# A change to a kernel

A Trainium2 kernel in raw Bass. Each change is traced through the code before it is run; then its result is given, and at the end why.

## The inputs

From the reference program:

~~~python
D_MODEL = 1024
BATCH = 1
SEQ = 256
DEPTH = 2
DEC_BATCH = 8
DEC_SEQ = 1
PAST_LEN = 2048
PAGE_SIZE = 128
SSD_HEADS = 16
SSD_HEAD_DIM = 64
SSD_INNER = SSD_HEADS * SSD_HEAD_DIM
SSD_GROUPS = 2
SSD_STATE = 128
SSD_CONV_DIM = SSD_INNER + 2 * SSD_GROUPS * SSD_STATE
CONV_WIDTH = 4
CHUNK = 128
LRU_HEADS = 16
LRU_BLOCK = 64
LRU_WIDTH = LRU_HEADS * LRU_BLOCK
LRU_C = 8.0
MIX_WIDTH = SSD_INNER + LRU_WIDTH
IN_WIDTH = SSD_INNER + SSD_CONV_DIM + SSD_HEADS + 2 * LRU_WIDTH
D_FF = 2816
N_EXPERTS = 8
TOP_K = 2
D_FF_EXPERT = 3584
N_DENSE = (DEPTH + 1) // 2
N_MOE = DEPTH // 2
EPS = 1e-6
kernel_name = "hymba_ssd_rglru_moe_step"
~~~

The reference program's inputs, by name, type and shape:

~~~text
x_prompt: float32 [1, 256, 1024]
x_sample: float32 [8, 1, 1024]
state_ssd: float32 [2, 8, 16, 64, 128]
state_ssd_conv: float32 [2, 8, 3, 1536]
state_lru: float32 [2, 8, 1024]
state_lru_conv: float32 [2, 8, 3, 1024]
ln_mix: float32 [2, 1024]
w_in: float32 [2, 1024, 4624]
ssd_conv_w: float32 [2, 4, 1536]
ssd_conv_b: float32 [2, 1536]
ssd_dt_bias: float32 [2, 16]
ssd_A_log: float32 [2, 16]
ssd_D: float32 [2, 16]
ssd_norm: float32 [2, 1024]
lru_conv_w: float32 [2, 4, 1024]
lru_conv_b: float32 [2, 1024]
lru_w_a: float32 [2, 16, 64, 64]
lru_b_a: float32 [2, 1024]
lru_w_x: float32 [2, 16, 64, 64]
lru_b_x: float32 [2, 1024]
lru_lambda: float32 [2, 1024]
lru_norm: float32 [2, 1024]
w_out: float32 [2, 2048, 1024]
ln_ffn: float32 [2, 1024]
ffn_w_gate: float32 [1, 1024, 2816]
ffn_w_up: float32 [1, 1024, 2816]
ffn_w_down: float32 [1, 2816, 1024]
moe_w_router: float32 [1, 1024, 8]
moe_w_gate: float32 [1, 8, 1024, 3584]
moe_w_up: float32 [1, 8, 1024, 3584]
moe_w_down: float32 [1, 8, 3584, 1024]
ln_final: float32 [1024]
~~~

## The kernel

This version passes the check below. Parts that the changes do not touch are left out, as marked.

~~~python
from contextlib import ExitStack
import concourse.bass as bass
from concourse import mybir
P = 128
F32 = mybir.dt.float32
F32R = mybir.dt.float32r
I32 = mybir.dt.int32
ALU = mybir.AluOpType
ACT = mybir.ActivationFunctionType
AX = mybir.AxisListType
LAYERS = 2
D = 1024
KD = D // P
TP, NB = 256, 8
T = TP + NB
Q = 128
NC = TP // Q
HEADS, HD, GROUPS, NS = 16, 64, 2, 128
CW = 4
XBC = 1536 // P
XT = 1024 // P
IN_W = 4624
COL_Z, COL_XBC, COL_DT, COL_XL, COL_GATE = 0, 1024, 2560, 2576, 3600
FF = 2816
FT = FF // P
NE, FE = 8, 3584
STEPS = FE // 512
EPS = 1e-6
LRU_C = 8.0
BIG = 1e30
TINY = 1e-30
RING = 6
UNIT = 2048
SPLITS = 3
SLOTS = P
SCATTERS = 7
PAR_LOADS = 2 * 17
SP, PE, ACTE, DVE = (mybir.EngineType.SP, mybir.EngineType.PE, mybir.EngineType.Activation, mybir.EngineType.DVE)
PASSES = 3
JOBS = NE * PASSES
PA = dict(ln_mix=0, conv_w=8, conv_b=56, ssd_norm=68, lru_norm=76, ln_ffn=84, b_a=92, b_x=100, lam=108)
PA_ROWS = 116
PB = dict(lconv_w=0, lconv_b=32, h0=40)
PB_ROWS = 104
PCOLS = PA_ROWS + PB_ROWS + 3 * 96 + 2 * 96
class BankPlan:
    def __init__(self):
        self.count = [0] * 8
        self.where = {}
    def add(self, bank, *name):
        assert name not in self.where, name
        self.where[name] = (bank, self.count[bank])
        self.count[bank] += 1
BA, BB, BN, Q0, Q1, Q2, Q3, Q4 = range(8)
SCAL_TILE = 4
XL_FIRST = 3
SAM_AT_Z = (1, 3, 5, 7)
SAM_AT_GATE = (1, 3)
DECAY_AT_Z = (2, 4, 6, 8)
DECAY_AT_GATE = (2, 4)
STATE_AT_Z = (3, 5, 7, 8)
def plan_fills():
    pl = BankPlan()
    tiles = [0]
    def tile(*name):
        pl.add((BA, BB)[tiles[0] % 2], *name)
        tiles[0] += 1
    samples = [0] * LAYERS
    def sample(l):
        pl.add((BN, Q0)[samples[l] % 2], "sam", l, samples[l])
        samples[l] += 1
# ... lines 72 to 75 left out
    for l in range(LAYERS):
# ... lines 77 to 90 left out
            for g in range(GROUPS):
                pl.add(Q1 + 2 * c + g, "state", l, c, g)
        for i in range(5):
            pl.add((Q1, Q2, Q3, Q4, BN)[i], "rows", l, i)
        for i in range(2):
            pl.add((BN, Q0)[i], "final", l, i)
        for m in range(XT):
            tile("z", l, m)
            pl.add(Q1 + m % 4, "cum", l, m)
            if m in SAM_AT_Z:
                sample(l)
        for m in range(XT):
            tile("ga", l, m)
            tile("gx", l, m)
        for i in range(2):
            sample(l)
        for g in range(GROUPS):
            tile("inter", l, g)
        for c in range(NC):
            for g in range(GROUPS):
                pl.add(Q1 + 2 * c + g, "intra", l, c, g)
        for m in range(XT):
            tile("gate", l, m)
            if m in SAM_AT_GATE:
                sample(l)
        for i in range(4):
            pl.add(Q1 + i, "yT", l, i)
        for g in range(GROUPS):
            pl.add((BN, Q0)[g], "ssd_norm", l, g)
        pl.add(Q1, "lru_norm", l)
        for i in range(2):
            pl.add(Q2 + i, "hrows", l, i)
# ... lines 123 to 140 left out
PLAN, TILES = plan_fills()
def dense_units():
    units = []
    def proj(kind, w, l, col, m_tiles, k_parts, last):
        for m in range(0, m_tiles, 2):
            for k0, kn in k_parts:
                units.append((w, l, k0, kn, col + m * P, last(m + 1)))
    for l in range(LAYERS):
        whole = [(0, KD)]
        for kind, col, n in (("xbc", COL_XBC, XBC), ("xl", COL_XL, XT), ("z", COL_Z, XT), ("gate", COL_GATE, XT)):
# ... lines 151 to 158 left out
UNITS = dense_units()
def expert_stream():
    out = []
    for s in range(STEPS + 1):
        if s < STEPS:
            out += [("g", s, 0), ("g", s, 1), ("u", s, 0), ("u", s, 1)]
        if s > 0:
            out += [("d", s - 1, 0), ("d", s - 1, 1)]
    return out
STREAM = expert_stream()
PER_JOB = len(STREAM)
assert PER_JOB % RING == 0 and PER_JOB % SPLITS == 0
def unit_of(kind, l, m):
    last = {"fg": ("fg", m | 1), "fu": ("fu", m | 1), "fd": ("fd", m | 1)}.get(kind, (kind, l, m | 1))
    return [i for i, u in enumerate(UNITS) if u[5] == last]
def trunk(nc, a, o):
    with ExitStack() as ctx:
        def sb(name, shape, dt=F32):
            return ctx.enter_context(nc.sbuf_tensor(name, shape, dt))
        def sem(name):
            return ctx.enter_context(nc.semaphore(name))
        bank = [ctx.enter_context(nc.psum_tensor(f"bank{i}", [P, 512], F32)) for i in range(8)]
# ... lines 181 to 185 left out
        before = sb("before", [P, P])
# ... lines 187 to 197 left out
        decay8 = sb("decay8", [P, LAYERS, XT])
        ndecay8 = sb("ndecay8", [P, LAYERS, XT])
        w_dt = sb("w_dt", [P, KD, HEADS])
        wring = sb("wring", [P, RING, UNIT])
        rs = sb("rs", [P, 3, T])
# ... lines 203 to 205 left out
        DT, DTA, CUM, DEC, WDEC = 4, 5, 0, 1, 2
# ... lines 207 to 209 left out
        ecum = sb("ecum", [P, HEADS])
# ... lines 211 to 217 left out
        arena = mixer_ctx.enter_context(nc.sbuf_tensor("arena", [P, 27200], F32))
        hn = mixer_ctx.enter_context(nc.sbuf_tensor("hn", [P, KD, T], F32))
        gate_w = mixer_ctx.enter_context(nc.sbuf_tensor("gate_w", [P, 2, XT, P], F32))
        xT = mixer_ctx.enter_context(nc.sbuf_tensor("xT", [P, KD, T], F32))
        at = [0]
        space = [arena]
        def carve(*shape):
            n = 1
            for s in shape:
                n *= s
            ap = space[0][:, at[0]:at[0] + n]
            at[0] += n
            names = "abcd"[:len(shape)]
            if len(shape) == 1:
                return ap
            return ap.rearrange(f"p ({' '.join(names)}) -> p {' '.join(names)}",
                                **{k: s for k, s in zip(names, shape)})
# ... lines 235 to 237 left out
        seg = carve(HEADS, NC, Q)
        xc = carve(XBC, T)
# ... lines 240 to 242 left out
        ig = carve(XT, T)
# ... lines 244 to 246 left out
        xlc = carve(XT, T)
        ysz = carve(XT, T)
        ygl_at = at[0]
        ht0 = carve(HEADS * HD)
# ... lines 251 to 253 left out
        ygl = carve(XT, T)
        dtx = carve(NC, HEADS, HD)
# ... lines 256 to 259 left out
        ytok = carve(NC, HEADS, HD)
        r_at = at[0]
        rg = carve(XT, T)
# ... lines 263 to 266 left out
        th = carve(XT, T)
# ... lines 268 to 315 left out
        evac = [sem(f"evac{i}") for i in range(8)]
# ... lines 317 to 322 left out
        gatew_landed = sem("gatew_landed")
# ... lines 324 to 332 left out
        conv_ready = sem("conv_ready")
# ... lines 334 to 343 left out
        ecum_ready = sem("ecum_ready")
# ... lines 345 to 349 left out
        seg_done = sem("seg_done")
        ytok_ready = sem("ytok_ready")
        gates_ready = sem("gates_ready")
        lru_exp = sem("lru_exp")
        mult_arg = sem("mult_arg")
        mult_ready = sem("mult_ready")
# ... lines 356 to 365 left out
        final_out = sem("final_out")
        rows_out = sem("rows_out")
# ... lines 368 to 398 left out
        def par_rows(i):
            return (PA_ROWS, PB_ROWS, 96, 96, 96, 96, 96)[i % 7]
        def st_view(t, l, b):
            return t[l, b].rearrange("(m h) p n -> (h p) m n", h=2)
        def fill(*name):
            return PLAN.where[name]
# ... lines 405 to 409 left out
        def col(l, table, name, i=0):
            base = 0 if table is PA else PA_ROWS
            c = base + table[name] + i
            return par[:, l, c:c + 1]
        def ssd_state_cols(l, k):
            c0 = PA_ROWS + PB_ROWS
            return par[:, l, c0:c0 + 288].rearrange("p (b k m) -> p k m b", b=NB, k=3)[:, k]
        def lru_state_cols(l, k):
            c0 = PA_ROWS + PB_ROWS + 288
            return par[:, l, c0:c0 + 192].rearrange("p (b k m) -> p k m b", b=NB, k=3)[:, k]
        moe0 = PLAN.count
        G_BANK, U_BANK, T_BANK, S_BANK = BA, BB, BN, Q0
        Y_BANKS, X_BANKS = (Q1, Q2), (Q3, Q4)
        block = ctx.enter_context(nc.Block())
        def slot_of_unit(i):
            return (i - len(UNITS)) % RING
# ... lines 426 to 431 left out
            def rows(view, tile, r0, n):
                nonlocal np_loads
                eng.dma_start(par_in[r0:r0 + n, tile, :], view).then_inc(par_landed, 16)
                np_loads += 1
# ... lines 436 to 462 left out
            def load(slot, view, e, k0, kn, c, cn):
                dst = wring[:, slot, :].rearrange("p (k n) -> p k n", k=kn)
                src = view[bass.ds(e, 1), :, k0:k0 + kn, c:c + cn].rearrange("a p k n -> p (a k) n")
                sp.dma_start(dst, src).then_inc(w_landed[slot], 16)
            def job(e, j, first):
                for p, (mat, s, h) in enumerate(STREAM):
                    if first and p < RING:
                        b, n = fill(*UNITS[len(UNITS) - RING + p][5])
                        sp.wait_ge(full[b], n + 1)
                    else:
                        sp.wait_ge(lo_ready, j * PER_JOB + p - RING + 1)
                    if mat == "d":
                        load(p % RING, ed, e, 4 * s + 2 * h, 2, 0, D)
                    else:
                        load(p % RING, eg if mat == "g" else eu, e, 4 * h, 4, 512 * s, 512)
# ... lines 478 to 514 left out
            def load_states(l, b):
                pool.dma_start(states[:, b % 2, :, :], st_view(a["state_ssd"], l, b)
                               ).then_inc(st_landed[b % 2], 16)
# ... lines 518 to 593 left out
        def _(pe):
            def begin(*name):
                b, n = fill(*name)
                if n:
                    pe.wait_ge(evac[b], n)
                return bank[b]
            def done(ins, *name):
                ins.then_inc(full[fill(*name)[0]], 1)
            def evacuated(*name):
                b, n = fill(*name)
                pe.wait_ge(evac[b], n + 1)
            def mm(out, lhsT, rhs, start=True, stop=True):
                return nc.tensor.matmul(out, lhsT, rhs, start=start, stop=stop)
            def flip(out, in_):
                k = in_.shape[0]
                return nc.tensor.transpose(out, in_, ident[0:k, 0:k])
            def unit_landed(i):
                s = slot_of_unit(i)
                before_it = sum(slot_of_unit(x) == s for x in range(i))
                pe.wait_ge(w_landed[s], 16 * (before_it + 1))
            def project(name, l, m, kind, rhs, k_tiles, rhs_ready=None):
                out = begin(*name)
                k = 0
                for i in unit_of(kind, l, m):
                    kn = UNITS[i][3]
                    unit_landed(i)
                    w = wring[:, slot_of_unit(i), 0:kn * 256].rearrange("p (k n) -> p k n", k=kn)
                    for kk in range(kn):
                        if rhs_ready:
                            rhs_ready(k)
                        ins = mm(out[:, 0:T], w[:, kk, (m % 2) * P:(m % 2) * P + P], rhs(k),
                                 start=k == 0, stop=k == k_tiles - 1)
                        k += 1
                assert k == k_tiles
                done(ins, *name)
            def spread_sample(l, b):
                out = begin("sam", l, b)
                for i in range(4):
                    ins = mm(out[:, i * P:(i + 1) * P], xc[:, XT + i, TP + b:TP + b + 1].to_broadcast([P, P]),
                             ident[:, :])
                done(ins, "sam", l, b)
            def mean_square(name, weight, squares, ready):
                out = begin(*name)
                for i, s in enumerate(squares):
                    ready(i)
                    ins = mm(out[:, 0:T], weight, s, start=i == 0, stop=i == len(squares) - 1)
                done(ins, *name)
# ... lines 641 to 655 left out
            for l in range(LAYERS):
                mean_square(("ln_mix", l), mean_d[:, :], [sq[:, m] for m in range(KD)],
                            lambda i: pe.wait_ge(sq_ready, 16 * l + i + 1))
                def normed(first, base):
                    return (lambda k: pe.wait_ge(hn_ready, base + k + 1)) if first else None
                for m in range(XBC):
                    project(("xbc", l, m), l, m, "xbc", lambda k: hn[:, k], KD, normed(m == 0, 16 * l))
# ... lines 663 to 715 left out
                for i in range(2):
                    out = begin("final", l, i)
                    evacuated("state", l, 1, i)
                    for q in range(4):
                        ins = flip(out[:, q * P:(q + 1) * P], htf[:, (4 * i + q) * P:(4 * i + q + 1) * P])
                    done(ins, "final", l, i)
                for m in range(XT):
                    project(("z", l, m), l, m, "z", lambda k: hn[:, k], KD)
                    out = begin("cum", l, m)
                    for i in range(2):
                        h = 2 * m + i
                        ins = mm(out[:, i * TP:(i + 1) * TP], ident[0:HEADS, h:h + 1].to_broadcast([HEADS, P]),
                                 dts[:, CUM, 0:TP])
                    done(ins, "cum", l, m)
                    if m in SAM_AT_Z:
                        spread_sample(l, SAM_AT_Z.index(m))
                pe.wait_ge(conv_ready, 22 * l + 22)
                pe.wait_ge(gatew_landed, 64 * (l + 1))
                for m in range(XT):
                    for i, kind in enumerate(("ga", "gx")):
                        out = begin(kind, l, m)
                        done(mm(out[:, 0:T], gate_w[:, i, m, :], xlc[:, m, :]), kind, l, m)
                for b in (4, 5):
                    spread_sample(l, b)
                for g in range(GROUPS):
                    out = begin("inter", l, g)
                    done(mm(out[:, :], xc[:, XT + 2 + g, Q:2 * Q], ht0[:, 512 * g:512 * g + 512]), "inter", l, g)
                for c in range(NC):
                    for g in range(GROUPS):
                        out = begin("intra", l, c, g)
                        pe.wait_ge(seg_done, 8 * l + 4 * g + 4)
                        for i in range(8):
                            h = 8 * g + i
                            ins = mm(out[:, i * HD:(i + 1) * HD], seg[:, h, c, :], dtx[:, c, h, :])
                        done(ins, "intra", l, c, g)
                for m in range(XT):
                    project(("gate", l, m), l, m, "gate", lambda k: hn[:, k], KD)
                    if m in SAM_AT_GATE:
                        spread_sample(l, 6 + SAM_AT_GATE.index(m))
                for c in range(NC):
                    for g in range(GROUPS):
                        evacuated("intra", l, c, g)
                for i in range(4):
                    out = begin("yT", l, i)
                    for mm_ in range(2):
# ... lines 761 to 764 left out
                for g in range(GROUPS):
                    mean_square(("ssd_norm", l, g), mean_g[:, :], [xc[:, 4 * g + i] for i in range(4)],
                                lambda i: pe.wait_ge(ysq_ready, l + 1))
                mean_square(("lru_norm", l), mean_d[:, :], [rg[:, m] for m in range(XT)],
                            lambda i: pe.wait_ge(lsq_ready, l + 1))
                for i in range(2):
                    out = begin("hrows", l, i)
# ... lines 772 to 774 left out
                for m in range(KD):
                    project(("out", l, m), l, m, "out",
                            lambda k: ysz[:, k] if k < XT else ygl[:, k - XT], 2 * XT,
                            (lambda k: pe.wait_ge(mix_ready, 16 * l + k + 1)) if m == 0 else None)
                mean_square(("ln_ffn", l), mean_d[:, :], [sq[:, m] for m in range(KD)],
                            lambda i: pe.wait_ge(sq_ready, 16 * l + 8 + i + 1))
                if l == 0:
                    for m in range(FT):
# ... lines 783 to 812 left out
            def gather(bank_ready, filled):
                for i in range(2):
                    out = bank_ready(i)
                    for q in range(4):
                        d0 = (4 * i + q) * P
                        for t in range(3):
                            n = P if t < 2 else NB
                            ins = mm(out[:, q * P:(q + 1) * P], hntok[0:n, t, d0:d0 + P], sel_m[0:n, t, :],
                                     start=t == 0, stop=t == 2)
                    filled(ins, i)
# ... lines 823 to 827 left out
            def product(out, a_hi, a_lo, slot, cols, start, stop):
                for i, (x, w) in enumerate(((a_hi, w_hi), (a_lo, w_hi), (a_hi, w_lo))):
                    ins = mm(out, x, w[:, slot, cols], start=start and i == 0, stop=stop and i == 2)
                return ins
            def gate_or_up(b, j, p, n):
                pe.wait_ge(evac[b], moe0[b] + n)
                for h in range(2):
                    pe.wait_ge(lo_ready, j * PER_JOB + p + h + 1)
                    for k in range(4):
                        c = slice(k * P, (k + 1) * P)
                        ins = product(bank[b][:, :], xg_hi[:, h, c], xg_lo[:, h, c], (p + h) % SPLITS,
                                      slice(512 * k, 512 * k + 512), h == 0 and k == 0, h == 1 and k == 3)
                    ins.then_inc(split_used if h == 0 else full[b], 1)
            def transposes(s, n):
                pe.wait_ge(evac[U_BANK], moe0[U_BANK] + n + 1)
                pe.wait_ge(evac[T_BANK], moe0[T_BANK] + n)
                for i in range(4):
                    ins = flip(bank[T_BANK][:, i * P:(i + 1) * P], act_h[:, s % 2, i * P:(i + 1) * P])
                ins.then_inc(full[T_BANK], 1)
            def down(s, j, p, n):
                pe.wait_ge(evac[T_BANK], moe0[T_BANK] + n + 1)
                for k in range(4):
                    if k % 2 == 0:
# ... lines 851 to 859 left out
            def scatter(p, n):
                t, h = p // 2, p % 2
                rows = P if t < 2 else NB
                pe.wait_ge(evac[S_BANK], moe0[S_BANK] + n)
                mm(bank[S_BANK][0:rows, :], sct[:, t, 0:rows], ysb[:, 512 * h:512 * h + 512]
                   ).then_inc(full[S_BANK], 1)
            def job(j):
# ... lines 867 to 882 left out
                def ready(i):
                    b = X_BANKS[i]
                    pe.wait_ge(evac[b], moe0[b] + j)
                    return bank[b]
                gather(ready, lambda ins, i: ins.then_inc(full[X_BANKS[i]], 1))
                pe.wait_ge(selg_ready, j + 1)
                pe.wait_ge(evac[S_BANK], moe0[S_BANK] + j * SCATTERS + 6)
                for t in range(3):
                    n = P if t < 2 else NB
# ... lines 892 to 908 left out
        def _(act):
            def filled(*name):
                b, n = fill(*name)
                act.wait_ge(full[b], n + 1)
                return bank[b]
            def evacd(ins, *name):
                ins.then_inc(evac[fill(*name)[0]], 1)
            def evacuated(*name):
                b, n = fill(*name)
                act.wait_ge(evac[b], n + 1)
            def f(out, in_, fn=ACT.Copy, **kw):
                return nc.scalar.activation(out, in_, fn, **kw)
            def rms(name, i):
                out = filled(*name)
                evacd(f(rs[:, i, :], out[:, 0:T], ACT.Sqrt, bias=eps[:, :]), *name)
            def start_sample(l, b):
                if 8 * l + b >= 2:
                    act.wait_ge(prod_ready, 8 * l + b - 1)
                evacd(f(sam_bc[:, b % 2, :], filled("sam", l, b)[:, :]), "sam", l, b)
                act.wait_ge(st_landed[b % 2], 16 * (4 * l + b // 2 + 1))
                for mt in range(XT):
                    v = states[:, b % 2, mt, :]
                    ins = f(v, v, scale=hexp[:, mt, b:b + 1])
                ins.then_inc(sdecay_ready, 1)
# ... lines 933 to 937 left out
            for l in range(LAYERS):
                rms(("ln_mix", l), 0)
                if l == 0:
                    act.wait_ge(heads_landed, 64)
                    f(a_neg[:, :], a_neg[:, :], ACT.Exp).then_inc(lam_step, 1)
                    act.wait_ge(lam_step, 2)
                    f(lam_t[:, 1], lam_t[:, 0], ACT.Exp).then_inc(lam_step, 1)
                    act.wait_ge(lam_step, 4)
                    f(lam_t[:, 3], lam_t[:, 2], ACT.Ln).then_inc(lam_step, 1)
                for m in range(XBC + 1):
                    if m < XBC:
                        evacd(f(raw[:, m, 3:], filled("xbc", l, m)[:, 0:T]), "xbc", l, m)
                    if m > 0:
                        act.wait_ge(conv_ready, 22 * l + m)
                        f(xc[:, m - 1, 0:TP], xc[:, m - 1, 0:TP], ACT.Silu).then_inc(xc_ready, 1)
                act.wait_ge(conv_ready, 22 * l + 13)
                f(xc[:, :, TP:T], xc[:, :, TP:T], ACT.Silu).then_inc(xc_ready, 1)
                act.wait_ge(dt_arg, l + 1)
                f(dts[:, 1, :], dts[:, 1, :], ACT.Exp).then_inc(dt_exp, 1)
                act.wait_ge(dt_w, l + 1)
                f(dts[:, 3, :], dts[:, 2, :], ACT.Ln).then_inc(dt_ln, 1)
# ... lines 959 to 964 left out
                f(sdt[:, 0:NB], dts[:, DTA, TP:T], ACT.Exp)
                f(dts[:, 3, 0:1], dts[:, CUM, TP - 1:TP], ACT.Exp).then_inc(dec_ready, 1)
                for m in range(XL_FIRST, XT):
                    evacd(f(xlraw[:, m, 3:], filled("xl", l, m)[:, 0:T]), "xl", l, m)
                evacuated("scal", l)
                f(ecum[:, :], tok[:, 4, :], ACT.Exp).then_inc(ecum_ready, 1)
                evacd(f(btok.rearrange("p c g n -> p (c g n)"), filled("btok", l)[:, :]), "btok", l)
                for g in range(GROUPS):
# ... lines 973 to 980 left out
                for m in range(XT + 1):
                    if m < XT:
                        evacd(f(ysz[:, m, :], filled("z", l, m)[:, 0:T]), "z", l, m)
                    if m > 0:
                        evacuated("cum", l, m - 1)
                        f(seg[:, 2 * m - 2:2 * m], seg[:, 2 * m - 2:2 * m], ACT.Exp).then_inc(segexp_ready, 1)
                    if m in DECAY_AT_Z:
                        start_sample(l, DECAY_AT_Z.index(m))
                act.wait_ge(rows_out, 64 * (l + 1))
                act.wait_ge(final_out, 16 * (l + 1))
                for m in range(XT):
                    evacd(f(rg[:, m, :], filled("ga", l, m)[:, 0:T], ACT.Sigmoid, bias=col(l, PA, "b_a", m)), "ga", l, m)
                    evacd(f(ig[:, m, :], filled("gx", l, m)[:, 0:T], ACT.Sigmoid, bias=col(l, PA, "b_x", m)), "gx", l, m)
                for g in range(GROUPS):
                    evacd(f(ytok[:, 0, 8 * g:8 * g + 8, :].rearrange("p h d -> p (h d)"), filled("intra", l, 0, g)[:, :]),
                          "intra", l, 0, g)
                b, n = fill("gx", l, XT - 1)
                act.wait_ge(evac[b], n + 1)
                b, n = fill("ga", l, XT - 1)
                act.wait_ge(evac[b], n + 1)
                for m in range(XT):
                    f(th[:, m, :], rg[:, m, :], ACT.Tanh, scale=ndecay8[:, l, m:m + 1])
                for m in range(XT):
                    ins = f(rg[:, m, :], rg[:, m, :], ACT.Exp, scale=decay8[:, l, m:m + 1])
                ins.then_inc(lru_exp, 1)
                start_sample(l, 4)
                act.wait_ge(mult_arg, l + 1)
                f(th[:, :, :], th[:, :, :], ACT.Sqrt).then_inc(mult_ready, 1)
                start_sample(l, 5)
                for i in range(2):
                    evacuated("z", l, XT - 1 - i)
                f(ysz[:, :, :], ysz[:, :, :], ACT.Silu).then_inc(z_ready, 1)
                for m in range(XT):
                    evacd(f(ygl[:, m, :], filled("gate", l, m)[:, 0:T], ACT.Gelu_apprx_tanh), "gate", l, m)
                    if m in DECAY_AT_GATE:
                        start_sample(l, 6 + DECAY_AT_GATE.index(m))
                act.wait_ge(yssd_ready, l + 1)
                f(xc[:, 0:XT, :], ysz[:, :, :], ACT.Square).then_inc(ysq_ready, 1)
                act.wait_ge(ylru_ready, l + 1)
                f(rg[:, :, :], ygl[:, :, :], ACT.Square).then_inc(lsq_ready, 1)
                for g in range(GROUPS):
                    rms(("ssd_norm", l, g), g)
# ... lines 1023 to 1036 left out
            def high_part(i):
                return f(xg_hi[:, i], bank[X_BANKS[i]][:, :]).then_inc(xg_hi_ready, 1)
# ... lines 1039 to 1042 left out
            act.wait_ge(max_ready, 1)
            f(ex[:, :, :], ex[:, :, :], ACT.Exp).then_inc(lexp_ready, 1)
            for i in range(2):
                filled("gather", i)
                high_part(i)
            def used(j, p):
                if p < 0:
                    j, p = j - 1, p + PER_JOB
                mat, s, h = STREAM[p]
                n = j * STEPS + s + 1
                if h == 0:
                    act.wait_ge(split_used, j * (PER_JOB // 2) + p // 2 + 1)
                elif mat == "d":
                    act.wait_ge(down_done, n)
                else:
                    b = G_BANK if mat == "g" else U_BANK
                    act.wait_ge(full[b], moe0[b] + n)
            def split(j, p, first=False):
                if not first:
                    used(j, p - SPLITS)
                slot = p % RING
                act.wait_ge(w_landed[slot], 16 * (landed0[slot] + j * (PER_JOB // RING) + p // RING + 1))
                f(w_hi[:, p % SPLITS, :], wring[:, slot, :]).then_inc(hi_ready, 1)
            def job(j, first_split=0):
                for p in range(PER_JOB + SPLITS):
# ... lines 1068 to 1076 left out
                    if (mat, h) == ("g", 1):
                        if s > 0:
                            act.wait_ge(full[T_BANK], moe0[T_BANK] + n)
                            f(at_hi[:, (s - 1) % 2], bank[T_BANK][:, :]).then_inc(at_hi_ready, 1)
                        f(act_g[:, s % 2, :], bank[G_BANK][:, :], ACT.Silu).then_inc(evac[G_BANK], 1)
                    if (mat, s, h) == ("d", STEPS - 2, 1):
                        act.wait_ge(full[T_BANK], moe0[T_BANK] + n + 2)
# ... lines 1084 to 1112 left out
        def _(dve):
            steps = [0]
            V = nc.vector
            def link(ins):
                steps[0] += 1
                ins.then_inc(dve_step, 1)
                dve.wait_ge(dve_step, steps[0])
            def filled(*name):
                b, n = fill(*name)
                dve.wait_ge(full[b], n + 1)
                return bank[b]
            def evacd(ins, *name):
                ins.then_inc(evac[fill(*name)[0]], 1)
            def evacuated(*name):
                b, n = fill(*name)
                dve.wait_ge(evac[b], n + 1)
            def stt(out, in0, scalar, in1, op0=ALU.mult, op1=ALU.add):
                return V.scalar_tensor_tensor(out=out, in0=in0, scalar=scalar, in1=in1, op0=op0, op1=op1)
            def tt(out, in0, in1, op):
                return V.tensor_tensor(out, in0, in1, op)
            def over(ap, *shape):
                return ap.unsqueeze(len(ap.shape)).broadcast_to(list(ap.shape) + list(shape))
            def softplus_tail(u, w, lw):
                link(V.tensor_scalar(w, w, -1.0, TINY, ALU.add, ALU.add))
                link(V.reciprocal(w, w))
                link(stt(lw, lw, TINY, w, ALU.add, ALU.mult))
                link(tt(lw, lw, u, ALU.mult))
# ... lines 1140 to 1151 left out
            def normed(name, l, gain):
                evacuated(*name)
                link(V.reciprocal(rs[:, 0, :], rs[:, 0, :]))
                for k in range(KD):
                    stt(hn[:, k, :], xT[:, k, :], col(l, PA, gain, k), rs[:, 0, :], ALU.mult, ALU.mult
                        ).then_inc(hn_ready, 1)
            def conv(l, src, dst, table, w, b, tiles, m):
                link(V.tensor_scalar(dst[:, m, 0:TP], src[:, m, 0:TP], col(l, table, w, m), col(l, table, b, m),
                                     ALU.mult, ALU.add))
                for k in range(1, CW):
                    ins = stt(dst[:, m, 0:TP], src[:, m, k:k + TP], col(l, table, w, k * tiles + m), dst[:, m, 0:TP])
                    if k < CW - 1:
                        link(ins)
                ins.then_inc(conv_ready, 1)
            def conv_sample(l, src, dst, table, w, b, tiles, state):
                c0 = (0 if table is PA else PA_ROWS)
                cols = lambda name, i: par[:, l, c0 + table[name] + i:c0 + table[name] + i + tiles]
                t0, t1 = cs_t[:, 0, 0:tiles, :], cs_t[:, 1, 0:tiles, :]
                link(tt(t0, state(l, 0), over(cols(w, 0), NB), ALU.mult))
                for k in range(1, CW):
                    x = state(l, k) if k < CW - 1 else src[:, :, 3 + TP:3 + T]
                    link(tt(t1, x, over(cols(w, k * tiles), NB), ALU.mult))
                    link(tt(t0, t0, t1, ALU.add))
                tt(dst[:, :, TP:T], t0, over(cols(b, 0), NB), ALU.add).then_inc(conv_ready, 1)
            def state(l, b):
                dve.wait_ge(sdecay_ready, 8 * l + b + 1)
                st = states[:, b % 2]
                for m in range(XT):
                    g = m // 4
                    ins = stt(st[:, m, :], sam_bc[:, b % 2, g * P:(g + 1) * P], sdx[:, m, b:b + 1], st[:, m, :])
                ins.then_inc(st_new, 1)
            for l in range(LAYERS):
                normed(("ln_mix", l), l, "ln_mix")
                if l == 0:
                    lam = par[:, :, PA["lam"]:PA["lam"] + XT]
                    dve.wait_ge(lam_step, 1)
                    link(V.tensor_scalar(a_neg[:, :], a_neg[:, :], -1.0, None, ALU.mult))
                    stt(lam_t[:, 0], lam, -1.0, lam, ALU.mult, ALU.min).then_inc(lam_step, 1)
                    dve.wait_ge(lam_step, 3)
                    V.tensor_scalar(lam_t[:, 2], lam_t[:, 1], 1.0, None, ALU.add).then_inc(lam_step, 1)
# ... lines 1192 to 1205 left out
                evacuated("dt", l)
                stt(dts[:, 1, :], dts[:, 0, :], -1.0, dts[:, 0, :], ALU.mult, ALU.min).then_inc(dt_arg, 1)
                dve.wait_ge(dt_exp, l + 1)
                V.tensor_scalar(dts[:, 2, :], dts[:, 1, :], 1.0, None, ALU.add).then_inc(dt_w, 1)
# ... lines 1210 to 1248 left out
                    evacuated("state", l, 0, g)
                    hs = slice(512 * g, 512 * g + 512)
                    link(tt(htf[:, hs].rearrange("p (h d) -> p h d", d=HD), ht0[:, hs].rearrange("p (h d) -> p h d", d=HD),
                            over(tok[:, 6, 8 * g:8 * g + 8], HD), ALU.mult))
                    out = filled("state", l, 1, g)
                    evacd(tt(htf[:, hs], htf[:, hs], out[:, :], ALU.add), "state", l, 1, g)
                for m in range(XT + 1):
                    if m < XT:
                        out = filled("cum", l, m)
                        for i in range(2):
                            h = 2 * m + i
                            for c in range(NC):
                                ins = V.tensor_scalar(seg[:, h, c, :], out[:, i * TP + c * Q:i * TP + (c + 1) * Q],
                                                      tok[:, 3 * c + 1, h:h + 1], 0.0, ALU.subtract, ALU.min)
                        evacd(ins, "cum", l, m)
                    if m > 0:
                        dve.wait_ge(segexp_ready, 8 * l + m)
                        g = (m - 1) // 4
                        v = seg[:, 2 * m - 2:2 * m]
                        tt(v, v, cbm[:, :, g, :].unsqueeze(1).broadcast_to([P, 2, NC, Q]), ALU.mult
                           ).then_inc(seg_done, 1)
                    if m in STATE_AT_Z:
                        state(l, STATE_AT_Z.index(m))
                dve.wait_ge(ecum_ready, l + 1)
                for g in range(GROUPS):
                    out = filled("inter", l, g)[:, :].rearrange("p (h d) -> p h d", d=HD)
                    evacd(tt(ytok[:, 1, 8 * g:8 * g + 8, :], out, over(ecum[:, 8 * g:8 * g + 8], HD), ALU.mult),
                          "inter", l, g)
                for g in range(GROUPS):
                    evacuated("inter", l, g)
                    out = filled("intra", l, 1, g)[:, :].rearrange("p (h d) -> p h d", d=HD)
                    v = ytok[:, 1, 8 * g:8 * g + 8, :]
                    evacd(tt(v, v, out, ALU.add), "intra", l, 1, g)
                dve.wait_ge(lru_exp, l + 1)
                for m0, m1_ in ((0, 3), (3, 6), (6, 8)):
                    n = (m1_ - m0) * T
                    flat = lambda x: x[:, m0:m1_, :].rearrange("p m t -> p (m t)")
                    tmp = seg.rearrange("p h c t -> p (h c t)")[:, 0:n]
                    link(tt(tmp, flat(rg), flat(rg), ALU.mult))
                    ins = stt(flat(th), tmp, 1.0, flat(th), ALU.add, ALU.mult)
                    if m1_ < XT:
                        link(ins)
                ins.then_inc(mult_arg, 1)
                link(tt(ig[:, :, :], ig[:, :, :], xlc[:, :, :], ALU.mult))
                state(l, 4)
                dve.wait_ge(mult_ready, l + 1)
                link(V.memset(th[:, :, 0:1], 1.0))
                link(tt(ig[:, :, :], ig[:, :, :], th[:, :, :], ALU.mult))
                for m in range(XT):
                    V.tensor_tensor_scan(th[:, m, 0:TP], rg[:, m, 0:TP], ig[:, m, 0:TP], 0.0, ALU.mult, ALU.add)
                h0 = par[:, l, PA_ROWS + PB["h0"]:PA_ROWS + PB["h0"] + 64].rearrange("p (b m) -> p m b", b=NB)
# ... lines 1300 to 1315 left out
                dve.wait_ge(z_ready, l + 1)
                tt(ysz[:, :, :], ysz[:, :, :], xc[:, 0:XT, :], ALU.mult).then_inc(yssd_ready, 1)
                for i in range(2):
                    evacuated("gate", l, XT - 1 - i)
                tt(ygl[:, :, :], ygl[:, :, :], th[:, :, :], ALU.mult).then_inc(ylru_ready, 1)
                for g in range(GROUPS):
                    evacuated("ssd_norm", l, g)
# ... lines 1323 to 1355 left out
            link(V.tensor_scalar(picked[:, :, :], picked[:, :, :], float(1.5), None, ALU.is_lt))
            tt(picked[:, :, :], picked[:, :, :], over(valid[:, :], NE), ALU.mult).then_inc(picks_ready, 1)
            link(V.reduce_max(m1[:, :], logit[:, :, :], AX.X))
            tt(ex[:, :, :], logit[:, :, :], over(m1[:, :], NE), ALU.subtract).then_inc(max_ready, 1)
            for t in range(3):
                n = P if t < 2 else NB
# ... lines 1362 to 1389 left out
            def choose(j, first=False):
                for i, table in enumerate((slot_of, picked_of, gate_of)):
                    ins = V.tensor_copy(cur[:, i, :].unsqueeze(1), table[:, bass.ds(j, 1), :])
                ins.then_inc(cur_ready, 1)
                dve.wait_ge(cur_ready, j + 1)
                for t in range(3):
                    ins = V.tensor_scalar(sel_m[:, t, :], iota[:, :], cur[:, 0, t:t + 1], cur[:, 1, t:t + 1],
                                          ALU.is_equal, ALU.mult)
                ins.then_inc(selm_ready, 1)
            def gated(j):
                dve.wait_ge(selm_ready, j + 1)
                for t in range(3):
                    ins = V.tensor_scalar(sel_g[:, t, :], sel_m[:, t, :], cur[:, 2, t:t + 1], None, ALU.mult)
                ins.then_inc(selg_ready, 1)
# ... lines 1404 to 1408 left out
            def add_back(p, n):
                t, h = p // 2, p % 2
                rows = P if t < 2 else NB
                dve.wait_ge(full[S_BANK], moe0[S_BANK] + n + 1)
                v = acc[0:rows, t, 512 * h:512 * h + 512]
                return tt(v, v, bank[S_BANK][0:rows, :], ALU.add)
            def split(j, p):
                dve.wait_ge(hi_ready, j * PER_JOB + p + 1)
                tt(w_lo[:, p % SPLITS, :], wring[:, p % RING, :], w_hi[:, p % SPLITS, :].bitcast(F32), ALU.subtract
                   ).then_inc(lo_ready, 1)
            def low_part(s, n):
                dve.wait_ge(at_hi_ready, n + 1)
                tt(at_lo[:, s % 2], bank[T_BANK][:, :], at_hi[:, s % 2].bitcast(F32), ALU.subtract
                   ).then_inc(evac[T_BANK], 1)
# ... lines 1423 to 1475 left out
_INS = ['x_prompt', 'x_sample', 'state_ssd', 'state_ssd_conv', 'state_lru', 'state_lru_conv', 'ln_mix', 'w_in',
# ... lines 1477 to 1479 left out
_OUTS = [(1, TP, D), (NB, 1, D), (LAYERS, 1, HEADS, HD, NS), (LAYERS, 1, 3, 1536), (LAYERS, 1, D),
         (LAYERS, 1, 3, D), (LAYERS, NB, HEADS, HD, NS), (LAYERS, NB, 3, 1536), (LAYERS, NB, D), (LAYERS, NB, 3, D)]
def kernel(**inputs):
# ... lines 1483 to 1486 left out
    arrays, ins, outs = {}, {}, []
    for name in _INS:
        v = _np.ascontiguousarray(inputs[name])
        arrays[f"in_{name}"] = v
        ins[name] = nc.dram_tensor(f"in_{name}", v.shape, mybir.dt.from_np(v.dtype), kind="ExternalInput").ap()
    for i, shape in enumerate(_OUTS):
        outs.append(nc.dram_tensor(f"out_{i}", shape, F32, kind="ExternalOutput").ap())
# ... lines 1494 to 1497 left out
~~~

## The check

Each version is built for the chip and then run in the instruction-level simulator with its race detector on. The run must end, and the outputs must be finite and agree with the reference within bounds. A version can fail by a data race, a semaphore race, a deadlock, NaN or inf, wrong values, a read of memory that it has not written, or a refusal by the build. The simulator fills memory that was never written with NaN and refuses most reads of bytes that still belong to an earlier tile. The race detector takes semaphore waits and drains, with what follows from them, as order. Queue order serves between TensorE's matmuls and transposes, except in the row-tile case below; on another engine it does not order a compute instruction's write after an earlier compute instruction's read, whatever the distance. It also counts as data races, when nothing orders them, two engines on one PSUM bank and 32-partition quadrant, reads included; two matmuls from different row tiles of one tiling mode into one bank and quadrant; and two Pool instructions in which different Q7 cores both read or both write the same 16 partitions, the cores being counted from each operand's start partition. A wait on an engine's compute instruction covers its earlier compute instructions. Most reads of SBUF or PSUM bytes last written under another tensor's name are refused, padding included.

## Change 1, to the kernel above

~~~diff
--- before.py
+++ after.py
@@ -54,11 +54,15 @@
 BA, BB, BN, Q0, Q1, Q2, Q3, Q4 = range(8)
 SCAL_TILE = 4
 XL_FIRST = 3
-SAM_AT_Z = (1, 3, 5, 7)
-SAM_AT_GATE = (1, 3)
-DECAY_AT_Z = (2, 4, 6, 8)
-DECAY_AT_GATE = (2, 4)
-STATE_AT_Z = (3, 5, 7, 8)
+LRU_GATES_AT = 2
+LRU_EXP_AT = 3
+LRU_MULT_AT = 7
+SAM_AT_Z = {-1: 0, 1: 1, 3: 2, 5: 3, 7: 4}
+SAM_AT_GATE = {1: 5, 3: 6, 4: 7}
+DECAY_AT_Z = {0: 0, 2: 1, 4: 2, 6: 3, 8: 4}
+DECAY_AT_GATE = {2: 5, 4: 6, 5: 7}
+STATE_AT_Z = {1: 0, 3: 1, 5: 2, 7: 3}
+INTRA_AT = 1
 def plan_fills():
     pl = BankPlan()
     tiles = [0]
@@ -94,25 +98,26 @@
             pl.add((Q1, Q2, Q3, Q4, BN)[i], "rows", l, i)
         for i in range(2):
             pl.add((BN, Q0)[i], "final", l, i)
+        sample(l)
         for m in range(XT):
             tile("z", l, m)
             pl.add(Q1 + m % 4, "cum", l, m)
             if m in SAM_AT_Z:
                 sample(l)
-        for m in range(XT):
-            tile("ga", l, m)
-            tile("gx", l, m)
-        for i in range(2):
-            sample(l)
-        for g in range(GROUPS):
-            tile("inter", l, g)
-        for c in range(NC):
-            for g in range(GROUPS):
-                pl.add(Q1 + 2 * c + g, "intra", l, c, g)
+            if m == LRU_GATES_AT:
+                for mt in range(XT):
+                    tile("ga", l, mt)
+                    tile("gx", l, mt)
         for m in range(XT):
             tile("gate", l, m)
             if m in SAM_AT_GATE:
                 sample(l)
+            if m == INTRA_AT:
+                for g in range(GROUPS):
+                    tile("inter", l, g)
+                for c in range(NC):
+                    for g in range(GROUPS):
+                        pl.add(Q1 + 2 * c + g, "intra", l, c, g)
         for i in range(4):
             pl.add(Q1 + i, "yT", l, i)
         for g in range(GROUPS):
@@ -719,6 +724,7 @@
                     for q in range(4):
                         ins = flip(out[:, q * P:(q + 1) * P], htf[:, (4 * i + q) * P:(4 * i + q + 1) * P])
                     done(ins, "final", l, i)
+                spread_sample(l, 0)
                 for m in range(XT):
                     project(("z", l, m), l, m, "z", lambda k: hn[:, k], KD)
                     out = begin("cum", l, m)
@@ -728,30 +734,30 @@
                                  dts[:, CUM, 0:TP])
                     done(ins, "cum", l, m)
                     if m in SAM_AT_Z:
-                        spread_sample(l, SAM_AT_Z.index(m))
-                pe.wait_ge(conv_ready, 22 * l + 22)
-                pe.wait_ge(gatew_landed, 64 * (l + 1))
-                for m in range(XT):
-                    for i, kind in enumerate(("ga", "gx")):
-                        out = begin(kind, l, m)
-                        done(mm(out[:, 0:T], gate_w[:, i, m, :], xlc[:, m, :]), kind, l, m)
-                for b in (4, 5):
-                    spread_sample(l, b)
-                for g in range(GROUPS):
-                    out = begin("inter", l, g)
-                    done(mm(out[:, :], xc[:, XT + 2 + g, Q:2 * Q], ht0[:, 512 * g:512 * g + 512]), "inter", l, g)
-                for c in range(NC):
-                    for g in range(GROUPS):
-                        out = begin("intra", l, c, g)
-                        pe.wait_ge(seg_done, 8 * l + 4 * g + 4)
-                        for i in range(8):
-                            h = 8 * g + i
-                            ins = mm(out[:, i * HD:(i + 1) * HD], seg[:, h, c, :], dtx[:, c, h, :])
-                        done(ins, "intra", l, c, g)
+                        spread_sample(l, SAM_AT_Z[m])
+                    if m == LRU_GATES_AT:
+                        pe.wait_ge(conv_ready, 22 * l + 22)
+                        pe.wait_ge(gatew_landed, 64 * (l + 1))
+                        for mt in range(XT):
+                            for i, kind in enumerate(("ga", "gx")):
+                                out = begin(kind, l, mt)
+                                done(mm(out[:, 0:T], gate_w[:, i, mt, :], xlc[:, mt, :]), kind, l, mt)
                 for m in range(XT):
                     project(("gate", l, m), l, m, "gate", lambda k: hn[:, k], KD)
                     if m in SAM_AT_GATE:
-                        spread_sample(l, 6 + SAM_AT_GATE.index(m))
+                        spread_sample(l, SAM_AT_GATE[m])
+                    if m == INTRA_AT:
+                        for g in range(GROUPS):
+                            out = begin("inter", l, g)
+                            done(mm(out[:, :], xc[:, XT + 2 + g, Q:2 * Q], ht0[:, 512 * g:512 * g + 512]), "inter", l, g)
+                        for c in range(NC):
+                            for g in range(GROUPS):
+                                out = begin("intra", l, c, g)
+                                pe.wait_ge(seg_done, 8 * l + 4 * g + 4)
+                                for i in range(8):
+                                    h = 8 * g + i
+                                    ins = mm(out[:, i * HD:(i + 1) * HD], seg[:, h, c, :], dtx[:, c, h, :])
+                                done(ins, "intra", l, c, g)
                 for c in range(NC):
                     for g in range(GROUPS):
                         evacuated("intra", l, c, g)
@@ -985,35 +991,36 @@
                         evacuated("cum", l, m - 1)
                         f(seg[:, 2 * m - 2:2 * m], seg[:, 2 * m - 2:2 * m], ACT.Exp).then_inc(segexp_ready, 1)
                     if m in DECAY_AT_Z:
-                        start_sample(l, DECAY_AT_Z.index(m))
-                act.wait_ge(rows_out, 64 * (l + 1))
-                act.wait_ge(final_out, 16 * (l + 1))
+                        start_sample(l, DECAY_AT_Z[m])
+                    if m == LRU_GATES_AT:
+                        act.wait_ge(rows_out, 64 * (l + 1))
+                        act.wait_ge(final_out, 16 * (l + 1))
+                        for mt in range(XT):
+                            evacd(f(rg[:, mt, :], filled("ga", l, mt)[:, 0:T], ACT.Sigmoid, bias=col(l, PA, "b_a", mt)),
+                                  "ga", l, mt)
+                            evacd(f(ig[:, mt, :], filled("gx", l, mt)[:, 0:T], ACT.Sigmoid, bias=col(l, PA, "b_x", mt)),
+                                  "gx", l, mt)
+                        for i in range(2):
+                            evacuated(("ga", "gx")[i], l, XT - 1)
+                    if 0 <= m - LRU_EXP_AT < XT // 2:
+                        pair = (2 * (m - LRU_EXP_AT), 2 * (m - LRU_EXP_AT) + 1)
+                        for mt in pair:
+                            f(th[:, mt, :], rg[:, mt, :], ACT.Tanh, scale=ndecay8[:, l, mt:mt + 1])
+                        for mt in pair:
+                            f(rg[:, mt, :], rg[:, mt, :], ACT.Exp, scale=decay8[:, l, mt:mt + 1]).then_inc(lru_exp, 1)
                 for m in range(XT):
-                    evacd(f(rg[:, m, :], filled("ga", l, m)[:, 0:T], ACT.Sigmoid, bias=col(l, PA, "b_a", m)), "ga", l, m)
-                    evacd(f(ig[:, m, :], filled("gx", l, m)[:, 0:T], ACT.Sigmoid, bias=col(l, PA, "b_x", m)), "gx", l, m)
-                for g in range(GROUPS):
-                    evacd(f(ytok[:, 0, 8 * g:8 * g + 8, :].rearrange("p h d -> p (h d)"), filled("intra", l, 0, g)[:, :]),
-                          "intra", l, 0, g)
-                b, n = fill("gx", l, XT - 1)
-                act.wait_ge(evac[b], n + 1)
-                b, n = fill("ga", l, XT - 1)
-                act.wait_ge(evac[b], n + 1)
-                for m in range(XT):
-                    f(th[:, m, :], rg[:, m, :], ACT.Tanh, scale=ndecay8[:, l, m:m + 1])
-                for m in range(XT):
-                    ins = f(rg[:, m, :], rg[:, m, :], ACT.Exp, scale=decay8[:, l, m:m + 1])
-                ins.then_inc(lru_exp, 1)
-                start_sample(l, 4)
-                act.wait_ge(mult_arg, l + 1)
-                f(th[:, :, :], th[:, :, :], ACT.Sqrt).then_inc(mult_ready, 1)
-                start_sample(l, 5)
+                    evacd(f(ygl[:, m, :], filled("gate", l, m)[:, 0:T], ACT.Gelu_apprx_tanh), "gate", l, m)
+                    if m in DECAY_AT_GATE:
+                        start_sample(l, DECAY_AT_GATE[m])
+                    if m == INTRA_AT:
+                        act.wait_ge(mult_arg, l + 1)
+                        f(th[:, :, :], th[:, :, :], ACT.Sqrt).then_inc(mult_ready, 1)
+                        for g in range(GROUPS):
+                            evacd(f(ytok[:, 0, 8 * g:8 * g + 8, :].rearrange("p h d -> p (h d)"),
+                                    filled("intra", l, 0, g)[:, :]), "intra", l, 0, g)
                 for i in range(2):
                     evacuated("z", l, XT - 1 - i)
                 f(ysz[:, :, :], ysz[:, :, :], ACT.Silu).then_inc(z_ready, 1)
-                for m in range(XT):
-                    evacd(f(ygl[:, m, :], filled("gate", l, m)[:, 0:T], ACT.Gelu_apprx_tanh), "gate", l, m)
-                    if m in DECAY_AT_GATE:
-                        start_sample(l, 6 + DECAY_AT_GATE.index(m))
                 act.wait_ge(yssd_ready, l + 1)
                 f(xc[:, 0:XT, :], ysz[:, :, :], ACT.Square).then_inc(ysq_ready, 1)
                 act.wait_ge(ylru_ready, l + 1)
@@ -1268,7 +1275,21 @@
                         tt(v, v, cbm[:, :, g, :].unsqueeze(1).broadcast_to([P, 2, NC, Q]), ALU.mult
                            ).then_inc(seg_done, 1)
                     if m in STATE_AT_Z:
-                        state(l, STATE_AT_Z.index(m))
+                        state(l, STATE_AT_Z[m])
+                    if m == LRU_MULT_AT:
+                        dve.wait_ge(lru_exp, XT * (l + 1))
+                        for m0, m1_ in ((0, 3), (3, 6), (6, 8)):
+                            n = (m1_ - m0) * T
+                            flat = lambda x: x[:, m0:m1_, :].rearrange("p m t -> p (m t)")
+                            tmp = rs.rearrange("p m t -> p (m t)")[:, 0:n]
+                            link(tt(tmp, flat(rg), flat(rg), ALU.mult))
+                            ins = stt(flat(th), tmp, 1.0, flat(th), ALU.add, ALU.mult)
+                            if m1_ < XT:
+                                link(ins)
+                        ins.then_inc(mult_arg, 1)
+                dve.wait_ge(mult_arg, l + 1)
+                link(tt(ig[:, :, :], ig[:, :, :], xlc[:, :, :], ALU.mult))
+                state(l, 4)
                 dve.wait_ge(ecum_ready, l + 1)
                 for g in range(GROUPS):
                     out = filled("inter", l, g)[:, :].rearrange("p (h d) -> p h d", d=HD)
@@ -1279,18 +1300,6 @@
                     out = filled("intra", l, 1, g)[:, :].rearrange("p (h d) -> p h d", d=HD)
                     v = ytok[:, 1, 8 * g:8 * g + 8, :]
                     evacd(tt(v, v, out, ALU.add), "intra", l, 1, g)
-                dve.wait_ge(lru_exp, l + 1)
-                for m0, m1_ in ((0, 3), (3, 6), (6, 8)):
-                    n = (m1_ - m0) * T
-                    flat = lambda x: x[:, m0:m1_, :].rearrange("p m t -> p (m t)")
-                    tmp = seg.rearrange("p h c t -> p (h c t)")[:, 0:n]
-                    link(tt(tmp, flat(rg), flat(rg), ALU.mult))
-                    ins = stt(flat(th), tmp, 1.0, flat(th), ALU.add, ALU.mult)
-                    if m1_ < XT:
-                        link(ins)
-                ins.then_inc(mult_arg, 1)
-                link(tt(ig[:, :, :], ig[:, :, :], xlc[:, :, :], ALU.mult))
-                state(l, 4)
                 dve.wait_ge(mult_ready, l + 1)
                 link(V.memset(th[:, :, 0:1], 1.0))
                 link(tt(ig[:, :, :], ig[:, :, :], th[:, :, :], ALU.mult))
~~~

### Trace

1. Hunks in order.
 - Constants: the tuples become dicts. `LRU_GATES_AT = 2`, `LRU_EXP_AT = 3`, `LRU_MULT_AT = 7` and `INTRA_AT = 1` are added.
 - `plan_fills`: sample 0 goes before the z loop, the ga/gx tiles inside z at m=2, and inter/intra inside the gate loop after m=1 (BA/BB, BN/Q0, Q1..Q4).
 - PE: the same moves. inter reads `ht0` and intra reads `seg` and `dtx`.
 - ACT: sigmoids at z m=2, Tanh/Exp pairs at m=3..6, and the gate loop before Silu on `ysz`. Sqrt and the `ytok[:, 0]` evacuation fall at gate m=1. `lru_exp` now rises by 8 per layer.
 - DVE: the multiplier block moves to z m=7 with `tmp` in `rs`. The `ig` product and `state(l, 4)` go before inter, and the old block is removed.

2. Do plan and PE agree? The plan has sample 0; then per m: z, cum, sample at 1, 3, 5, 7, and 16 gate tiles after m=2. Then come gate 0, gate 1, sample 5, inter 0 and 1, four intra, gate 2, and so on, with samples 6 and 7 at gate m=3 and 4. PE issues the same sequence. `SAM_AT_Z[-1]` is never a loop index, but `spread_sample(l, 0)` stands explicitly. Samples count 0 to 7 in both, so names and counts agree.

3. Can the sample chain deadlock?
 - `start_sample` b waits `prod_ready` 8l+b-1, which needs state b-2.
 - ACT m=4 (b=2) needs state 0, at DVE m=1, after `segexp_ready` 8l+1 from ACT m=1.
 - ACT m=6 (b=3) needs state 1, at DVE m=3. ACT m=8 (b=4) needs state 2, at DVE m=5.
 - Gate m=2 (b=5) needs state 3, at DVE m=7. Gate m=4 (b=6) needs state 4, now before inter, whose `sdecay_ready` 8l+5 comes from ACT m=8.
 - Gate m=5 (b=7) needs state 5, in left-out lines after `mult_ready`, which ACT raises at gate m=1.
 - PE sample 7 at gate m=4 needs the bank of sample 5, evacuated at ACT gate m=2.
 No cycle appears in the printed lines.

4. Does the multiplier block stall? DVE m=7 waits `lru_exp` at 8(l+1). ACT gives two increments at each of m=3, 4, 5, 6, so 8 by m=6. ACT m=8 waits on cum 7, which DVE evacuates before that wait. ACT gate m=1 waits `mult_arg` l+1, raised by DVE at m=7, then intra 0. PE intra waits `seg_done` 8l+8 from DVE m=8, fed by ACT m=8. That path is open.

5. Is `rs` large enough and free? It has 3*264 = 792 columns, and the largest n is 3*264 = 792. The `hn` reads of `rs` are earlier DVE instructions, covered by later `link` waits. ACT rewrites `rs` in `rms` for `ssd_norm`, behind `yssd_ready`, which DVE raises later. Both inputs of the first product are in the arena and the output is SBUF, legal for VectorE.

6. Are `rg` and `th` settled before the moved reads? ACT waits `rows_out` 64(l+1) and `final_out` 16(l+1) before the first `rg` write, as before. `evacuated(("ga", "gx")[i], l, XT - 1)` covers the sigmoid writes before Tanh and Exp read them. DVE reads `rg` and `th` after all 8 Exp increments, which cover the earlier Tanh writes. Which engine issues those output DMAs, and after which wait, is left out.

7. Is `hexp` ready for sample 0 at ACT m=0? The sam 0 fill comes after PE's `evacuated("state", l, 1, i)`, a DVE increment just before the z loop. Any DVE write before that point is therefore covered through PE. The writer of `hexp` itself is not printed.

8. What else does the moved inter pass over? PE now runs gate 0 and gate 1 before `mm(out[:, :], xc[:, XT + 2 + g, Q:2 * Q], ht0[:, 512 * g:512 * g + 512])`. ACT evacuates the gates with `f(ygl[:, m, :], ... ACT.Gelu_apprx_tanh)`. Do `ygl` and `ht0` share bytes? The layout reads `ygl_at = at[0]`, `ht0 = carve(HEADS * HD)`, three left-out lines, `ygl = carve(XT, T)`. An address named for `ygl`, taken before `ht0`, is of use if `at[0]` is set back to it ahead of `ygl`. `ht0` is 1024 columns and `ygl` is 8*264 = 2112, so `ht0` fits under it. The rewinding line is not printed, so this is a strong inference and not a fact.

9. Taking that overlay, the old order was closed. Every gate fill stood behind inter on PE, and the Trainium skill's TensorE page says matmuls complete in program order, so ACT's wait on `full` for gate 0 covered the `ht0` reads. In the new order:
 - Gate 0 writes `ygl` columns 0..263 and gate 1 writes 264..527.
 - BA and BB alternate: gate 0 in bank X, gate 1 in bank Y, inter 0 in X, inter 1 in Y.
 - `begin("inter", l, 0)` waits for the evacuation of gate 0, so `ht0` columns 0..263 already hold gelu output when inter 0 reads them.
 - Nothing makes inter 0 wait for gate 1's evacuation in Y. ACT waits only for gate 1's fill, which precedes inter 0.
 - PE reading `ht0[:, 0:512]` and ACT writing columns 264..527 are thus unordered over 264..511.
 The result is a SBUF data race plus overwritten state. It arises in layer 0.

10. Could a sample or state wait order them by accident? PE between gate 1 and inter 0 runs `spread_sample(l, 5)`, whose `begin` waits for sample 3's evacuation at ACT z m=6, before gate 1's Gelu. `seg_done` is waited only at intra, after both inter matmuls. ACT's earlier gate writes wait on nothing after inter. The pair stays open.

11. Remaining places. Silu on `ysz` after the gate loop keeps its waits on z 7 and z 6, and DVE waits `z_ready` later. `ytok[:, 0]` still follows its intra fill. `mult_arg` and `mult_ready` each rise once a layer. No semaphore count is off.

12. Weighing. The printed synchronisation holds for banks, counts and progress. The riskiest new access is ACT's write of `ygl` for gates 0 and 1 ahead of PE's inter read of `ht0`. If `ygl` starts at `ygl_at`, gate 1 against inter 0 has no order on any schedule, and the race detector should report it before values are compared; the overwritten columns from gate 0 rank behind as wrong values. If the two do not overlap, the printed lines would let the change pass. The forecast is a data race in layer 0.

Verdict before the run: it fails with a data race (chance of passing: 21 in 100).

### Result

The version failed with a data race.

~~~text
RaceCondition: Single-core race (core 0)
READ(arena) without proper synchronization with prior op WRITE(arena) which is Activation instruction #193, but this READ is only synchronized with Activation instructions through #192.
Prior Instruction I-6055 : ACT Activation wait:S[full0]>=28 out=[dt.float32@arena_set+13888:[[27200, 128], [1, 264]]] in=[dt.float32@bank0_set:[[512, 128], [1, 264]], 0, 1, 0] func=ActivationFunctionType.Gelu_apprx_tanh  update:S[evac0]++1
Current Instruction I-2039 :  PE Matmult wait:S[evac1]>=27 out=[dt.float32@bank1_set:[[512, 128], [1, 512]]] in=[dt.float32@arena_set+13624:[[27200, 128], [1, 512]], dt.float32@arena_set+6864:[[27200, 128], [1, 128]]] start_tensor_calc=True stop_tensor_calc=True tile_size=(128, 128) tile_position=(0, 0)  update:S[full1]++1
~~~

## Trying a fix

Step 9 found this. The prior write at `arena_set+13888`, 264 columns, is gate 1's Gelu; the PE read at 13624, 512 columns, is inter 0 on `ht0`. As 13888 - 264 = 13624, `ygl` starts at `ht0`. Both inter matmuls must precede gate 0.

~~~diff
--- before.py
+++ after.py
@@ -109,4 +109,6 @@
                     tile("ga", l, mt)
                     tile("gx", l, mt)
+        for g in range(GROUPS):
+            tile("inter", l, g)
         for m in range(XT):
             tile("gate", l, m)
@@ -114,6 +116,4 @@
                 sample(l)
             if m == INTRA_AT:
-                for g in range(GROUPS):
-                    tile("inter", l, g)
                 for c in range(NC):
                     for g in range(GROUPS):
@@ -743,4 +743,7 @@
                                 out = begin(kind, l, mt)
                                 done(mm(out[:, 0:T], gate_w[:, i, mt, :], xlc[:, mt, :]), kind, l, mt)
+                for g in range(GROUPS):
+                    out = begin("inter", l, g)
+                    done(mm(out[:, :], xc[:, XT + 2 + g, Q:2 * Q], ht0[:, 512 * g:512 * g + 512]), "inter", l, g)
                 for m in range(XT):
                     project(("gate", l, m), l, m, "gate", lambda k: hn[:, k], KD)
@@ -748,7 +751,4 @@
                         spread_sample(l, SAM_AT_GATE[m])
                     if m == INTRA_AT:
-                        for g in range(GROUPS):
-                            out = begin("inter", l, g)
-                            done(mm(out[:, :], xc[:, XT + 2 + g, Q:2 * Q], ht0[:, 512 * g:512 * g + 512]), "inter", l, g)
                         for c in range(NC):
                             for g in range(GROUPS):
~~~

Gate 0 now fills after both `ht0` reads, so ACT's wait on `full` orders every `ygl` write behind them. Plan and PE move alike. Gate 0 newly waits for DVE's inter 0 evacuation; that needs only ACT's z loop and `state(l, 4)`, whose sample is filled at z m=7, so no cycle appears. The remaining risk is a later fault in left-out lines that the race hid, which looks smaller than even. Chance of passing: 79 in 100.

The patched version passed the check.

The pass confirms that issuing both inter matmuls ahead of gate 0 cures the fault; nothing ran on a chip. "Both" asks too much: inter 1 reads `ht0` from column 512, clear of gate 0, so it need only precede gate 1. The wait `dve.wait_ge(ecum_ready, l + 1)`, which the forecast does not name, is met by an ACT instruction ahead of ACT's z loop, so it adds no cycle. Given up is running gates 0 and 1 ahead of inter; intra stays where the change put it.

## Why change 1 failed

The deciding rule comes from the message and the check: accesses of two engines to the same bytes, at least one of them a write, need an order that follows from semaphore waits or drains. Before the change, inter preceded each gate fill on PE, so ACT's wait on `full` covered the `ht0` reads. A chip would be harmed: inter 0 is made to wait until gate 0 has overwritten its first columns, and the Trainium skill's overview calls unsynchronised concurrent access a real hazard.

The trace in hindsight. The forecast was right, and by the right cause. Steps 8 and 9 decided it. Step 8 rested on the left-out carving lines and said so; the message settles the overlay. It also bears out step 10: the samples add no wait that orders the pair. Step 7's writer of `hexp`, step 6's output DMAs and step 3's left-out state 5 were open; the patched version keeps those moves and passed the check. The overwritten state named in step 9 is absent there, because inter now reads `ht0` before any gate fill.

To carry over. When a matmul is moved past projections whose results another engine evacuates, check whether those destinations are carved over the matmul's operands. Where they are, each evacuation that overwrites an operand must be ordered behind the matmul, for example by a fill that is issued after it. A wait of the matmul for the evacuation gives an order too, but the matmul then reads the overwritten bytes.
